# A change to a kernel

A Trainium2 kernel in raw Bass. Each change is traced through the code before it is run; then its result is given, and at the end why.

## The inputs

From the reference program:

~~~python
D_MODEL = 1024
BATCH = 1
SEQ = 256
DEPTH = 2
N_MIXERS = 2
N_A = (DEPTH + 1) // 2
N_B = DEPTH // 2
SSM_EXPAND = 2
D_INNER = SSM_EXPAND * D_MODEL
SSM_HEAD_DIM = 64
SSM_HEADS = D_INNER // SSM_HEAD_DIM
SSM_GROUPS = 8
SSM_HPG = SSM_HEADS // SSM_GROUPS
SSM_STATE = 128
CONV_K = 4
CONV_DIM = D_INNER + 2 * SSM_GROUPS * SSM_STATE
SSM_IN_DIM = D_INNER + CONV_DIM + SSM_HEADS
NORM_GROUP = D_INNER // SSM_GROUPS
CHUNK = 128
DT_MIN = 0.001
DT_MAX = 0.1
MLA_HEADS = 16
Q_LORA = 384
KV_LORA = 256
QK_NOPE = 64
QK_ROPE = 32
V_DIM = 64
QK_DIM = QK_NOPE + QK_ROPE
MLA_IN_DIM = Q_LORA + KV_LORA + QK_ROPE
ROPE_THETA = 10000.0
Q_BLOCK = 128
D_FF = 2816
EPS = 1e-6
N_A_LAYERS = DEPTH // 2
N_B_LAYERS = DEPTH - N_A_LAYERS
CONV_WIDTH = 3
N_HEADS = 8
HEAD_DIM = 64
ATT_WIDTH = N_HEADS * HEAD_DIM
RMS_EPS = 1e-6
_drawn_inputs = setup_inputs
def setup_inputs(seed=0):
    out = dict(first_inputs(seed))
    for name, value in second_inputs(seed + 1).items():
        if name != "x":
            out[name + "_2"] = value
    return out
def setup_inputs(seed=0):
    import zlib
    import numpy as np
    out = dict(_drawn_inputs(seed))
    spreads = {}
    factors = {'mla_q_a_norm': 7.234,
     'mla_kv_a_norm': 4.603,
     'mla_q_norm': 7.662,
     'mla_k_norm': 7.533,
     'norm_a_2': 3.686,
     'norm_kv_2': 8.0,
     'norm_b_2': 8.0,
     'norm_f_2': 2.858}
    for name, (base, spread) in spreads.items():
        noise = np.random.default_rng([zlib.crc32(name.encode()), seed]).standard_normal(out[name].shape)
        drawn = base * np.exp(spread * noise) if base else spread * noise
        out[name] = __import__('jax').numpy.asarray(drawn.astype(out[name].dtype))
    for name, factor in factors.items():
        out[name] = (out[name] * factor).astype(out[name].dtype)
    return out
~~~

## The kernel

This version passes the check below. Parts that the changes do not touch are left out, as marked.

~~~python
from contextlib import ExitStack
import numpy as np
import concourse.bass as bass
from concourse import mybir
P = 128
T = 256
TB = T // P
D = 1024
KD = D // P
FF = 2816
KF = FF // P
CW = 256
NC = FF // CW
UNIT = 2048
FIRST = UNIT // 2
RING = 4
DI = 2048
G, R, HP = 8, 4, 64
NH = G * R
# ... lines 20 to 22 left out
QK = NOPE + ROPE
# ... lines 24 to 37 left out
PHASES = ["ffn0", "mamba", "ffn1", "ffn2", "mla", "ffn3", "conv", "stick"]
SSM_NORM, CQ_NORM, NORM_A, NORM_KV, NORM_B = (2 * P + n for n in (32, 48, 53, 61, 69))
# ... lines 40 to 55 left out
def weight_norm(u):
    def first(name):
# ... lines 58 to 113 left out
    for name, first in (("y", 13), ("decay", 12), ("state", 13)):
# ... lines 115 to 118 left out
    last = range(n_u - deep, n_u)
# ... lines 120 to 122 left out
        self.unit = self.split = self.turn = self.high = 0
        self.pair = 0
        self.gate = self.norm = self.sums = self.scaled = 0
# ... lines 126 to 130 left out
def program(nc, t, out):
# ... lines 132 to 135 left out
    with ctx:
        def sem(name):
            return ctx.enter_context(nc.semaphore(name))
        def sb(name, shape, dt=F32):
            return ctx.enter_context(nc.sbuf_tensor(name, shape, dt))
        def overlaid(*specs):
            with ExitStack() as inner:
                return [inner.enter_context(nc.sbuf_tensor(*s)) for s in specs]
        decay_rows = nc.dram_tensor("decay_rows", (NH, T), F32).ap()
        raw = sb("raw", [P, RING, UNIT])
# ... lines 146 to 152 stand in the diff
        ident = sb("ident", [P, P])
        upto = sb("upto", [P, P])
        from_ = sb("from_", [P, P])
        future = sb("future", [P, P])
        ones = sb("ones", [P, P])
        ident_b = sb("ident_b", [P, P], BF16)
        causal_b = sb("causal_b", [P, P], BF16)
        strict_b = sb("strict_b", [P, P], BF16)
        cols = sb("cols", [P, 4, P])
        minus_half = sb("minus_half", [P, NH])
# ... lines 163 to 168 stand in the diff
        d_skip = sb("d_skip", [P, NH])
        q_gain = sb("q_gain", [P, QK])
        k_gain = sb("k_gain", [P, QK])
        gcols = sb("gcols", [P, 2])
        pos_i = sb("pos_i", [P, TB], I32)
        pos = sb("pos", [P, TB])
        inv_freq = sb("inv_freq", [P, HALF])
# ... lines 176 to 179 left out
        hT_hi, hT_lo = overlaid(("hT_hi", [P, KF, T], F32R), ("hT_lo", [P, KF, T], F32R))
# ... lines 181 to 188 left out
        zr1, _, zn0, zr0, _, zn1 = overlaid(
# ... lines 190 to 194 left out
        sg, h, junk, xn = overlaid(("sg", [P, TB, CW], F32), ("h", [P, TB, CW], F32),
                                   ("junk", [P, D], F32), ("xn", [P, TB, D], F32))
        (sz, _, ys, xsT, off, dtv, dta, dte, dt, ea, dA, nacs, eacs, dend, gss, gms, grs, sz0) = overlaid(
            ("sz", [P, TB, 512], F32), ("_junk", [P, D], F32), ("ys", [P, TB, DI], F32),
            ("xsT", [P, 4, T], F32), ("off", [P, GW], F32), ("dtv", [P, TB, NH], F32), ("dta", [P, TB, NH], F32),
            ("dte", [P, TB, NH], F32), ("dt", [P, TB, NH], F32), ("ea", [P, NH], F32),
            ("dA", [P, TB, NH], F32), ("nacs", [P, TB, NH], F32),
            ("eacs", [P, NH], F32), ("dend", [P, NH], F32), ("gss", [P, TB, G], F32),
# ... lines 203 to 210 left out
        (_, pm, _, pT) = overlaid(
            ("_kv", [P, TB, MH, NOPE + VD + 1], F32), ("pm", [P, 3, 512], F32),
            ("_q1", [P, MH, QK], F32), ("pT", [P, 2, 512], F32))
        (c_sb, g_sb, v_sb, y_sb, _, ct, ft) = overlaid(
            ("c_sb", [P, T], F32), ("g_sb", [P, T], F32), ("v_sb", [P, T], F32), ("y_sb", [P, T], F32),
            ("_xn2", [P, D + TB * D], F32), ("ct", [P, TB, 512], F32), ("ft", [P, 4, T], F32))
# ... lines 217 to 222 stand in the diff
            ("_junk2", [P, 2 * D], F32), ("rows", [P, 4, P], F32),
            ("causal", [P, P], F32), ("strict", [P, P], F32))
        sb("region_g", [P, 9024])
        def psum(name, n):
            return ctx.enter_context(nc.psum_tensor(name, [P, n, 512], F32))
        acc = psum("acc", 4)
        tr = psum("tr", 2)
        aux = psum("aux", 2)
# ... lines 231 to 233 left out
        raw_landed = [sem(f"raw_landed{i}") for i in range(RING)]
        hi_ready = sem("hi_ready")
        lo_ready = sem("lo_ready")
        unit_used = sem("unit_used")
        half_done = sem("half_done")
        acc_read = [sem(f"acc_read{i}") for i in range(4)]
        turned = sem("turned")
        turn_hi = sem("turn_hi")
        tr_read = [sem(f"tr_read{i}") for i in range(2)]
        x_landed = [[sem(f"x_landed{b}{half}") for half in range(2)] for b in range(TB)]
        norms_landed = sem("norms_landed")
        rows_landed = sem("rows_landed")
        cols_ready = sem("cols_ready")
        cols_turned = sem("cols_turned")
        small_landed = sem("small_landed")
# ... lines 249 to 254 stand in the diff
        gain_landed = sem("gain_landed")
        columns_done = sem("columns_done")
        pool_chain = sem("pool_chain")
        dve_chain = sem("dve_chain")
# ... lines 259 to 317 left out
        def bank(p, b):
            return acc[:, 2 * (p % 2) + b, :]
        def acc_done(eng, p, b, more=0):
            if p < 0:
                return
            eng.wait_ge(acc_read[2 * (p % 2) + b], p // 2 + 1 + more)
        def acc_free(inst, p, b, n=1):
            inst.then_inc(acc_read[2 * (p % 2) + b], n)
        def turn_done(eng, k, more=0):
            eng.wait_ge(tr_read[k % 2], k // 2 + 1 + more)
        def turn_free(inst, k):
            inst.then_inc(tr_read[k % 2], 1)
# ... lines 330 to 345 left out
        def heads(ap, n):
            return ap.rearrange("p (r l) -> p r l", r=n)
        row_parts = [
# ... lines 349 to 368 left out
        row_tiles = [(0, 48), (1, 128), (2, NORM_B + 8 - 2 * P), (3, 24)]
        @block.sync
        def _(sp):
            c = Place()
            def load_rows(part, landed):
                at, count, src = part
# ... lines 375 to 387 left out
            def down_unit(f, u, k0):
                dst = raw[:, u % RING, :].rearrange("p (k n) -> p k n", k=2)
                src = matrix(t["ffn_w_down"][f // 2, f % 2])[:, bass.ds(k0, 2), :]
# ... lines 391 to 395 left out
            def ffn(f):
# ... lines 397 to 426 left out
            def whole(w, k_tiles, per, c0, width):
                for k in range(0, k_tiles, per):
                    dst = raw[:, c.unit % RING, 0:per * width].rearrange("p (k n) -> p k n", k=per)
                    src = matrix(w)[:, k:k + per, c0:c0 + width]
# ... lines 431 to 441 left out
            def mla():
# ... lines 443 to 467 left out
            sp.dma_start(f_gain[:], across(t["norm_f_2"], D)).then_inc(f_landed, 16)
# ... lines 469 to 475 left out
        def _(pe):
            c = Place()
            def product(o, lh, ll, rh, rl, start, stop, skip=False):
                pe.matmul(o, lh, rh, start=start, stop=False, skip_group_check=skip)
                pe.matmul(o, lh, rl, start=False, stop=False, skip_group_check=skip)
                return pe.matmul(o, ll, rh, start=False, stop=stop, skip_group_check=skip)
            def claim(p, b, more=0):
                acc_done(pe, p - 2, b, more)
            def claim_turn(k, more=0):
                if k >= 2:
                    turn_done(pe, k - 2, more)
            def turn(blocks, k, more=0):
                claim_turn(k, more)
                for at, src in blocks:
                    n = src.free_size()
                    last = pe.transpose(tr[0:n, k % 2, at:at + P], src, ident[:])
                last.then_inc(turned, 1)
            def input_turn(name, tb, half):
                src = x if unscaled(name) else xn
# ... lines 495 to 517 left out
            def scaled_step(quarter, between=lambda: None):
# ... lines 519 to 528 left out
                turn_done(pe, k + 2)
                quarter(0, 1)
                quarter(1, 1)
                turn_done(pe, k + 3)
# ... lines 533 to 539 stand in the diff
                    pe.wait_ge(lo_ready, u + 1 + lap)
                stride = stride or width
                for kk in range(nk):
# ... lines 543 to 549 stand in the diff
                    last.then_inc(unit_used, 1)
                elif mark:
                    last.then_inc(mark, 1)
            def feature_unit(u, p, k0, source=(xT_hi, xT_lo), s0=0):
                pe.wait_ge(lo_ready, u + 1)
                for kk in range(4):
                    k = k0 + kk
# ... lines 557 to 562 left out
                last.then_inc(unit_used, 1)
            def feature_tile(u, p, k0, ft, done=False):
                pe.wait_ge(lo_ready, u + 1)
# ... lines 566 to 570 left out
                if done:
                    last.then_inc(unit_used, 1)
            def sum_units(source, k_tiles, ready, middle=lambda: None):
# ... lines 574 to 576 left out
                def part(n, tb):
                    u = u0 + n
                    ts = slice(tb * P, (tb + 1) * P)
                    if tb == 0:
                        pe.wait_ge(lo_ready, u + 1)
# ... lines 582 to 594 left out
                    if tb:
                        last.then_inc(unit_used, 1)
# ... lines 597 to 609 left out
                if c.next == "end":
                    for nh in range(2):
                        claim(p + 1, nh)
                        for k in range(k_tiles):
                            at = k % 2 * D + nh * 512
                            w = slice(at, at + 512)
                            last = product(bank(p + 1, nh), source[0][:, k, P:T], source[1][:, k, P:T],
                                           w_hi[:, (u0 + k // 2) % RING, w], w_lo[:, (u0 + k // 2) % RING, w],
                                           k == 0, k == k_tiles - 1)
# ... lines 619 to 633 stand in the diff
                    piece(0, 0, 1)
                    input_turn(c.name, 0, 1)
                    piece(0, 1, 0)
                    input_turn(c.name, 1, 1)
                    piece(0, 1, 1)
                    turn_done(pe, k + 2)
                    piece(1, 0, 0)
                    turn_done(pe, k + 3)
                    piece(1, 0, 1)
                    piece(1, 1, 0)
                    piece(1, 1, 1)
# ... lines 645 to 670 stand in the diff
                def gate_part(quarter, tb):
                    half, second = quarter // 2, quarter % 2
                    token_unit(c.unit + half, c.pair, 2 * quarter, 2, KD, 512, tbs=(tb,), at=FIRST * second,
                               done=tb == 1 and second == 1)
                def dt_part(tb):
                    claim(c.pair + 1, tb)
                    if tb == 0:
                        pe.wait_ge(lo_ready, c.unit + 3)
                    slot, ts = (c.unit + 2) % RING, slice(tb * P, (tb + 1) * P)
# ... lines 680 to 683 left out
                    if tb:
                        last.then_inc(unit_used, 1)
# ... lines 686 to 694 left out
                def small(n, only=None):
                    for name, g in mamba_slots(n):
# ... lines 697 to 699 left out
                        if name == "dt":
# ... lines 701 to 705 left out
                            last.then_inc(turned, 1)
                            c.turn += 1
                        elif name == "acs":
# ... lines 709 to 717 left out
                            pe.matmul(end, upto[:], dA[:, 0, :], start=False, stop=True, skip_group_check=True)\
                                .then_inc(turned, 1)
# ... lines 720 to 733 left out
                        elif name == "cb":
# ... lines 735 to 739 left out
                            if g < G:
                                if g == 0:
                                    pe.wait_ge(conv_done, 4)
                                for tb in range(TB):
                                    ts = slice(tb * P, (tb + 1) * P)
# ... lines 745 to 793 left out
            def mla():
# ... lines 795 to 797 left out
                def block(u, s, tb, k0, nk, first, last, width, source, at=0, stride=None):
# ... lines 799 to 802 left out
                    stride = stride or width
                    ts = slice(tb * P, (tb + 1) * P)
# ... lines 805 to 818 left out
                def token_turn(kind, tb, quad):
                    src, scaled = {"q": (q_tok, q_scaled), "k": (k_tok, k_scaled)}[kind]
# ... lines 821 to 990 left out
            def stick():
# ... lines 992 to 1070 left out
                def values(j):
# ... lines 1072 to 1080 left out
                    for kb in range(2):
                        for hd in (2 * j, 2 * j + 1):
                            at = 64 * (hd % 2)
                            w = zr[hd // 4][:, hd % 4, :]
                            last = pe.matmul(bank(pv, j % 2)[at:at + 64, kb * P:T], s_v[:, kb, 64 * hd:64 * hd + 64],
                                             w[:, T:] if kb else w[:, 0:T], start=kb == 0, stop=kb == 1,
                                             skip_group_check=True)
# ... lines 1088 to 1102 left out
            def turn_rows(n, count):
                pe.transpose(aux[:, n == 0, n % 4 * P:n % 4 * P + count], rows[0:count, n, :],
                             ident[0:count, 0:count]).then_inc(cols_turned, 1)
# ... lines 1106 to 1122 left out
        def _(act):
# ... lines 1124 to 1129 left out
            def split(u, lap=None):
                n = cols_of_unit[u]
                if lap is None:
                    act.wait_ge(raw_landed[u % RING], landed[u])
                    if u >= RING:
                        act.wait_ge(unit_used, u - RING + 1)
                else:
                    act.wait_ge(raw_landed[u % RING], lap * (32 // RING) + landed[u])
                    act.wait_ge(unit_used, lap + (u - RING + 1))
                norm = weight_norm(u)
                if norm is None:
                    inst = act.activation(w_hi[:, u % RING, 0:n], raw[:, u % RING, 0:n], ACT.Copy)
                else:
                    for a, b, n in norm:
                        inst = act.activation(w_hi[:, u % RING, a:b], raw[:, u % RING, a:b], ACT.Copy, scale=col(n))
                inst.then_inc(hi_ready, 1)
            def split_to(u):
                while c.split < min(u, n_units):
                    split(c.split)
                    c.split += 1
            def high(dst, at, k, scale, last):
# ... lines 1151 to 1153 left out
            def split_first(u, part):
# ... lines 1155 to 1159 left out
                for half in range(n):
                    at = slice(part * FIRST + half * FIRST // n, part * FIRST + (half + 1) * FIRST // n)
                    act.activation(w_hi[:, u, at], raw[:, u, at], ACT.Copy).then_inc(hi_ready if part else first_hi, 1)
                c.split = u + part
            def first_high(tb, half):
                act.wait_ge(turned, c.turn + 1)
# ... lines 1166 to 1176 left out
            def input_high(tb):
                for half in range(2):
                    act.wait_ge(turned, c.turn + 1)
                    if not unscaled(c.name):
                        act.activation(xT_hi[:, 4 * half:4 * half + 4, tb * P:(tb + 1) * P],
                                       heads(tr[:, c.turn % 2, :], 4), ACT.Copy).then_inc(turn_hi, 1)
# ... lines 1183 to 1225 left out
            def sums(k_tiles):
                c.unit += k_tiles // 2
                c.pair += 2
                split_to(c.unit + (1 if c.next in SCALED else 2))
            def ffn(f):
                u0, p0 = c.unit, c.pair
                layer_input() if u0 else opening()
# ... lines 1233 to 1259 stand in the diff
                sums(KF)
            def mamba():
                layer_input()
                split_to(c.unit + 5)
                act.wait_ge(unit_used, c.unit + 2)
                for tb in range(TB):
                    acc_free(act.activation(sz0[:, tb, :], bank(c.pair, tb), ACT.Silu), c.pair, tb)
                for tb in range(TB):
                    if tb:
                        act.wait_ge(unit_used, c.unit + 3)
# ... lines 1270 to 1288 left out
                def small(n):
# ... lines 1290 to 1293 left out
                    for name, g, k in sorted(slots, key=lambda slot: slot[0] != "decay"):
                        if name == "acs":
                            act.wait_ge(turned, k + 1)
                            act.activation(eacs[:], tr[:, k % 2, NH:2 * NH], ACT.Exp)
                            act.activation(dend[:], tr[:, k % 2, (TB + 1) * P:(TB + 1) * P + NH], ACT.Exp, scale=-1.0)
                            sums = tr[:, k % 2, 0:TB * NH].rearrange("p (b n) -> p b n", b=TB)
# ... lines 1300 to 1303 left out
                        elif name == "btok":
                            act.wait_ge(turned, k + 1)
                            turn_free(act.activation(Btok[:, 4 * g:4 * g + 4, :].rearrange("p g n -> p (g n)"),
                                                     tr[:, k % 2, :], ACT.Copy), k)
                        elif name == "xs":
                            act.wait_ge(turned, k + 1)
                            turn_free(act.activation(ys[:, 0, 512 * g:512 * (g + 1)], tr[:, k % 2, :], ACT.Copy), k)
                            act.wait_ge(xs_made, g + 1)
                            act.activation(ys[:, 1, 512 * g:512 * (g + 1)], aux[:, 1, :], ACT.Copy).then_inc(xs_read, 1)
# ... lines 1313 to 1323 left out
                        elif name == "state":
                            act.wait_ge(state_made, g + 1)
                            act.activation(state[:], aux[:, 0, 0:GW], ACT.Copy).then_inc(state_read, 1)
                            if g + 3 < G:
                                act.wait_ge(turned, ky[0] + 1)
                                sum_rows(g + 3)
                        elif name == "g":
                            for tb in range(TB):
                                act.wait_ge(turned, k + tb + 1)
# ... lines 1333 to 1401 left out
            def mla():
# ... lines 1403 to 1407 left out
                def read_proj(tb, part):
                    p, b = mla_bank(2 * tb + part)
                    at, width = ((0, 512), (512, 160))[part]
# ... lines 1411 to 1414 left out
                    acc_free(act.activation(proj[:, tb, at:at + width], bank(p0 + p, b)[:, 0:width], ACT.Copy,
                                            scale=rstd[:, tb:tb + 1]), p0 + p, b)
# ... lines 1417 to 1677 left out
        def _(dve):
            c = Place()
            linked = [0]
            def note(inst):
                linked[0] += 1
                inst.then_inc(dve_chain, 1)
                return linked[0]
            def link(inst):
                dve.wait_ge(dve_chain, note(inst))
            def split(u, lap=0):
                n = cols_of_unit[u]
                dve.wait_ge(hi_ready, u + 1 + lap)
                norm = weight_norm(u)
                if norm is None:
                    inst = dve.tensor_tensor(w_lo[:, u % RING, 0:n], raw[:, u % RING, 0:n],
                                             w_hi[:, u % RING, 0:n].bitcast(F32), ALU.subtract)
                else:
                    for a, b, n in norm:
                        inst = dve.scalar_tensor_tensor(w_lo[:, u % RING, a:b], raw[:, u % RING, a:b], col(n),
                                                        w_hi[:, u % RING, a:b].bitcast(F32), ALU.mult, ALU.subtract)
                inst.then_inc(lo_ready, 1)
            def split_to(u):
                while c.split < min(u, n_units):
                    split(c.split)
                    c.split += 1
            def split_half(u, half):
# ... lines 1704 to 1707 left out
                if half:
                    inst.then_inc(lo_ready, 1)
# ... lines 1710 to 1715 left out
            def input_low(name, tb, halves=(0, 1)):
                for half in halves:
                    c.high += 1
                    dve.wait_ge(turn_hi, c.high)
# ... lines 1720 to 1761 left out
            def last_sums(scale):
                for n, (tb, nh) in enumerate(((0, 0), (0, 1), (1, 0), (1, 1))):
                    if tb:
                        dve.wait_ge(last_half, nh + 1)
                    else:
                        dve.wait_ge(half_done, c.sums)
                    xs = x[:, tb, 512 * nh:512 * (nh + 1)]
# ... lines 1769 to 1772 left out
            def sums(k_tiles, scale):
                c.unit += k_tiles // 2
                split_to(c.unit + (1 if c.next in SCALED else 2))
                c.sums += 1
                if c.sums == 1:
                    for landed_x in x_landed[0] + x_landed[1]:
# ... lines 1779 to 1785 stand in the diff
                else:
                    dve.wait_ge(half_done, c.sums)
                    add(0, 0)
                    add(0, 1)
                    if c.next in SCALED:
                        scale_input(c.next, 0)
                        split_to(c.unit + 2)
                        input_low(c.next, 0, (0,))
                        c.pieces += 1
                        dve.wait_ge(columns_done, c.pieces)
                        add(1, 0)
                        dve.wait_ge(unit_used, c.unit)
                        add(1, 1)
                        input_low(c.next, 0, (1,))
                    else:
                        input_low(c.next, 0)
                        dve.wait_ge(unit_used, c.unit)
                        add(1, 0)
                        add(1, 1)
                c.pair += 2
            def ffn(f):
                u0, p0 = c.unit, c.pair
                layer_input() if u0 else opening()
# ... lines 1809 to 1844 stand in the diff
                c.pair += 2
                p0, u0 = c.pair, c.unit
                split_to(u0 + 3)
                def time_steps(k):
                    dve.wait_ge(turned, k + 1)
                    dve.wait_ge(small_landed, SMALLS)
                    inst = dve.tensor_tensor(dtv[:], tr[:, k % 2, 0:TB * NH].rearrange("p (b n) -> p b n", b=TB),
# ... lines 1852 to 1861 left out
                def small(n, conv_step=None):
                    for name, g in mamba_slots(n):
# ... lines 1864 to 1867 left out
                        elif name == "cb":
                            cb_turn[0] = k
                            dve.wait_ge(turned, k + 1)
# ... lines 1871 to 1879 left out
                            elif g >= 2:
                                dve.wait_ge(dve_chain, note(inst))
                            if g >= 2:
                                v = ys[:, 1, (g - 2) * GW:(g - 1) * GW]
                                dve.tensor_tensor(v, v, off[:], ALU.add).then_inc(y_done, 1)
# ... lines 1885 to 1897 left out
                        elif name == "y":
                            dve.wait_ge(turned, k + 1)
# ... lines 1900 to 1912 left out
                        elif name == "g":
                            for tb in range(TB):
                                c.high += 1
                                dve.wait_ge(turn_hi, c.high)
# ... lines 1917 to 1938 left out
                def gate(j):
                    dve.wait_ge(y_done, 2 * j + 2)
                    for tb in range(TB):
                        acc_done(dve, p0 + 7 + j if j else p0 - 2, tb)
                        v = ys[:, tb, 512 * j:512 * (j + 1)]
                        dve.tensor_tensor(v, v, (sz if j else sz0)[:, tb, :], ALU.mult).then_inc(z_done, 1)
# ... lines 1945 to 1974 left out
            def mla():
# ... lines 1976 to 2058 left out
                def residual(tb):
                    p = p0 + SUM_PAIR[tb]
                    for nh in range(2):
                        xs = x[:, tb, 512 * nh:512 * (nh + 1)]
# ... lines 2063 to 2173 left out
            def stick():
                layer_input()
                for n in range(3):
                    split_to(c.unit + 4)
                    c.unit += 2
                    dve.wait_ge(unit_used, c.unit)
# ... lines 2180 to 2189 left out
                def soft(two):
# ... lines 2191 to 2194 left out
                    dve.tensor_tensor(dst, dst, ln, ALU.add).then_inc(zl_ready, 1)
# ... lines 2196 to 2210 left out
                for j in range(SH // 2):
# ... lines 2212 to 2219 left out
                    inst = dve.tensor_tensor(xT_lo[:, j, :], og[:, j % 2, :], xT_hi[:, j, :].bitcast(F32), ALU.subtract)
                    if j < 2:
                        inst.then_inc(oT_lo_ready, 1)
                    else:
                        acc_free(inst, pv, j % 2)
                c.pair += SH // 4
                sums(AW // P, 1.0)
            def copy_columns(n, count):
                dve.wait_ge(cols_turned, n + 1)
                dve.tensor_copy(cols[:, n, 0:count], aux[:, n == 0, n % 4 * P:n % 4 * P + count]).then_inc(cols_ready, 1)
            def rotation():
                dve.wait_ge(small_landed, SMALLS)
                dve.wait_ge(consts, 9)
                link(dve.tensor_copy(pos[:], pos_i[:]))
                for tb in range(TB):
                    link(dve.tensor_scalar(angle[:, tb, :], inv_freq[:], pos[:, tb:tb + 1], None, ALU.mult))
                link(dve.tensor_scalar(wraps[:], angle[:], 1.0 / (2.0 * np.pi), WHOLE, ALU.mult, ALU.add))
                link(dve.tensor_scalar(wraps[:], wraps[:], -WHOLE, None, ALU.add))
# ... lines 2238 to 2245 left out
            def split_first(u, part):
# ... lines 2247 to 2254 left out
                inst.then_inc(lo_ready if part else first_lo, 1)
                c.split = u + part
            def first_low(tb, half):
                c.high += 1
                dve.wait_ge(turn_hi, c.high)
# ... lines 2260 to 2275 left out
        def _(pool):
# ... lines 2277 to 2297 left out
            def small_loads():
                for dst, src, n in ((dt_bias, t["ssm_dt_bias"][0], NH), (a_log, t["ssm_a_log"][0], NH),
                                    (d_skip, t["ssm_d"][0], NH), (q_gain, t["mla_q_norm"][0], QK),
                                    (k_gain, t["mla_k_norm"][0], QK)):
                    pool.dma_start(dst[:], across(src, n)).then_inc(small_landed, 16)
# ... lines 2303 to 2323 left out
            def mamba():
# ... lines 2325 to 2356 left out
                def gated_norm(j):
                    pool.wait_ge(z_squared, j + 1)
                    gs = (slice(None), slice(None), slice(2 * j, 2 * j + 2))
# ... lines 2360 to 2369 left out
                    if n >= 18 and n < 21:
                        gated_norm(n - 18)
# ... lines 2372 to 2378 stand in the diff
                g2 = q_gain[:, NOPE + HALF:].unsqueeze(1).to_broadcast([P, TB, HALF])
                for table, at, v, w in ((rope_a, 0, cos, g1), (rope_a, HALF, cos, g2),
# ... lines 2381 to 2439 left out
            run = {"mamba": mamba, "mla": mla, "conv": short_conv, "stick": stick}
            for name in c.layers():
                if name[:3] == "ffn":
# ... lines 2443 to 2449 stand in the diff
       "ssm_conv_b", "ssm_dt_bias", "ssm_a_log", "ssm_d", "ssm_norm_w", "ssm_w_out", "mla_w_in",
       "mla_q_a_norm", "mla_kv_a_norm", "mla_w_q_b", "mla_w_kv_b", "mla_q_norm", "mla_k_norm", "mla_w_out",
# ... lines 2452 to 2466 left out
~~~

## The check

Each version is built for the chip and then run in the instruction-level simulator with its race detector on. The run must end, and the outputs must be finite and agree with the reference within bounds. A version can fail by a data race, a semaphore race, a deadlock, NaN or inf, wrong values, a read of memory that it has not written, or a refusal by the build. The simulator fills memory that was never written with NaN and refuses most reads of bytes that still belong to an earlier tile.

## Change 1, to the kernel above

~~~diff
--- before.py
+++ after.py
@@ -146,7 +146,8 @@
         w_hi = sb("w_hi", [P, RING, UNIT], F32R)
         w_lo = sb("w_lo", [P, RING, UNIT], F32R)
         x = sb("x", [P, TB, D])
-        xT_hi, xT_lo = overlaid(("xT_hi", [P, KD, T], F32R), ("xT_lo", [P, KD, T], F32R))
+        (xT,) = overlaid(("xT", [P, 2, KD, T], F32R))
+        xT_hi, xT_lo = xT[:, 0], xT[:, 1]
         _, t1, _, t2 = overlaid(("_x1", [P, 5 * T], F32), ("t1", [P, 512], F32), ("_x2", [P, 6 * T], F32),
                                 ("t2", [P, 512], F32))
         sb("region_x", [P, 2 * KD * T])
@@ -163,6 +164,7 @@
         square_sum = sb("square_sum", [P, TB + 2])
         mean_square = sb("mean_square", [P, TB])
         rstd = sb("rstd", [P, TB])
+        half_rstd = sb("half_rstd", [P, 4, TB])
         newton, rot = overlaid(("newton", [P, 2, MH], F32), ("rot", [P, 4, HALF], F32))
         dt_bias = sb("dt_bias", [P, NH])
         a_log = sb("a_log", [P, NH])
@@ -217,6 +219,8 @@
         (s_kT, _, s_v, s_qT, s_g, og) = overlaid(
             ("s_kT", [P, 4, T], F32), ("_xn", [P, D + TB * D], F32), ("s_v", [P, TB, AW], F32),
             ("s_qT", [P, 4, T], F32), ("s_g", [P, 4, T], F32), ("og", [P, 2, T], F32))
+        _, gs, rB, gb, ub = overlaid(("_f1", [P, 4 * D], F32), ("gs", [P, 2, T], F32), ("rB", [P, T], F32),
+                                ("gb", [P, 2, T], F32), ("ub", [P, 2, T], F32))
         (f_gain,) = overlaid(("f_gain", [P, D], F32))
         _, in_gain = overlaid(("_g1", [P, 6 * D], F32), ("in_gain", [P, D], F32))
         (_, rows, causal, strict) = overlaid(
@@ -249,6 +253,12 @@
         consts = sem("consts")
         masks_ready = sem("masks_ready")
         gated = sem("gated")
+        gate_copied = sem("gate_copied")
+        up_copied = sem("up_copied")
+        gate_scaled = sem("gate_scaled")
+        hidden_made = sem("hidden_made")
+        hidden_done = sem("hidden_done")
+        aux_read = [sem(f"aux_read{b}") for b in range(2)]
         squared = sem("squared")
         rstd_ready = sem("rstd_ready")
         xn_ready = sem("xn_ready")
@@ -533,7 +543,7 @@
                 quarter(2, 1)
                 quarter(3, 1)
             def token_unit(u, p, k0, nk, kt, width, lap=0, tbs=(0, 1), source=(xT_hi, xT_lo), at=0, done=True, mark=None,
-                           stride=None, first=0):
+                           stride=None, first=0, spare=False):
                 if first:
                     pe.wait_ge(first_lo, first)
                 else:
@@ -543,7 +553,8 @@
                     for tb in tbs:
                         ts = slice(tb * P, (tb + 1) * P)
                         w = slice(kk * stride + at, kk * stride + at + width)
-                        last = product(bank(p, tb)[:, 0:width], source[0][:, k0 + kk, ts], source[1][:, k0 + kk, ts],
+                        o = aux[:, tb, :] if spare else bank(p, tb)
+                        last = product(o[:, 0:width], source[0][:, k0 + kk, ts], source[1][:, k0 + kk, ts],
                                        w_hi[:, u % RING, w], w_lo[:, u % RING, w],
                                        k0 + kk == 0, k0 + kk == kt - 1)
                 if done:
@@ -619,15 +630,17 @@
                         last.then_inc(last_half, 1)
             def ffn(f):
                 u0, p0 = c.unit, c.pair
-                claim(p0, 0)
-                claim(p0, 1)
+                a0 = 6 * f
+                if f:
+                    for tb in range(TB):
+                        pe.wait_ge(aux_read[tb], a0)
                 def first_part(half, tb):
-                    token_unit(u0 + half, p0, 4 * half, 4, KD, 512, tbs=(tb,), done=tb == 1)
+                    token_unit(u0 + half, p0, 4 * half, 4, KD, 512, tbs=(tb,), done=tb == 1, spare=True)
                 if u0 == 0:
                     k = c.turn - 2
                     def piece(u, part, tb):
                         token_unit(u, p0, 4 * u + 2 * part, 2, KD, 512, tbs=(tb,), done=part == 1 and tb == 1,
-                                   at=FIRST * part, first=0 if part else u + 1)
+                                   at=FIRST * part, first=0 if part else u + 1, spare=True)
                     turn_done(pe, k)
                     piece(0, 0, 0)
                     turn_done(pe, k + 1)
@@ -645,26 +658,65 @@
                 else:
                     first_step(first_part)
                 k0 = c.turn
-                def h_turn(k, lap=0):
-                    for tb in range(TB):
-                        acc_done(pe, p0 + (k - k0), tb, lap)
-                    turn([(ft * T + tb * P, h[:, tb, ft * P:(ft + 1) * P])
-                          for ft in range(2) for tb in range(TB)], k, lap)
-                with pe.Fori(0, NC // 2) as i:
-                    for j in range(2):
-                        u, p = u0 + 2 + 2 * j, p0 + 1 + j
-                        for b in range(TB):
-                            claim(p, b, i)
-                        token_unit(u, p, 0, 4, KD, 512, lap=4 * i)
-                        h_turn(k0 + j, i)
-                        token_unit(u + 1, p, 4, 4, KD, 512, lap=4 * i)
-                c.unit, c.pair, c.turn = u0 + 2 * NC, p0 + NC, k0 + NC
-                if f == 0:
-                    pe.wait_ge(rows_landed, 16 * (len(row_parts) - 1))
-                    for tile in row_tiles[1:]:
-                        turn_rows(*tile)
-                sum_units((hT_hi, hT_lo), KF, lambda n: turn_done(pe, k0 + n),
-                          middle=lambda: h_turn(k0 + NC - 1))
+                def chunk_half(u, k_first, gate_bank, up_bank, lap, marks=False):
+                    pe.wait_ge(lo_ready, u + 1 + lap)
+                    for kk in range(4):
+                        k = k_first + kk
+                        for g, bank_of in enumerate((gate_bank, up_bank)):
+                            for ft in range(2):
+                                w = slice(kk * 512 + g * CW + ft * P, kk * 512 + g * CW + ft * P + P)
+                                o = bank_of(ft)
+                                pe.matmul(heads(o, 2), w_hi[:, u % RING, w], xT[:, :, k, :], start=k == 0, stop=False,
+                                          skip_group_check=True)
+                                last = pe.matmul(o[:, 0:T], w_lo[:, u % RING, w], xT[:, 0, k, :], start=False,
+                                                 stop=k == KD - 1, skip_group_check=True)
+                                if marks and g == 0 and kk == 3:
+                                    last.then_inc(turned, 1)
+                    last.then_inc(unit_used, 1)
+                def acc_half(half, lap):
+                    chunk_half(u0 + 2 + half, 4 * half, lambda ft: bank(p0, ft), lambda ft: bank(p0 + 1, ft), 4 * lap)
+                def claim_acc(lap):
+                    for p in (p0, p0 + 1):
+                        for b in range(2):
+                            claim(p, b, lap)
+                def spare_chunk(lap):
+                    for b in range(2):
+                        claim_turn(k0 + 2 + (b - k0) % 2, lap)
+                        pe.wait_ge(aux_read[b], a0 + 1 + lap)
+                    for half in range(2):
+                        chunk_half(u0 + 4 + half, 4 * half, lambda ft: tr[:, ft, :], lambda ft: aux[:, ft, :], 4 * lap,
+                                   marks=half == 1)
+                claim_acc(0)
+                acc_half(0, 0)
+                for tb in range(TB):
+                    pe.wait_ge(aux_read[tb], a0 + 1)
+                turn([(ft * T + tb * P, h[:, tb, ft * P:(ft + 1) * P]) for ft in range(2) for tb in range(TB)], k0)
+                claim_turn(k0 + 1)
+                for tb in range(TB):
+                    last = pe.matmul(tr[:, (k0 + 1) % 2, tb * P:(tb + 1) * P], rstd[:, tb:tb + 1].to_broadcast([P, P]),
+                                     ident[:], start=True, stop=True)
+                last.then_inc(turned, 1)
+                acc_half(1, 0)
+                spare_chunk(0)
+                with pe.Fori(1, NC // 2) as i:
+                    claim_acc(i)
+                    acc_half(0, i)
+                    acc_half(1, i)
+                    spare_chunk(i)
+                c.unit, c.pair, c.turn = u0 + 2 * NC, p0 + NC - 1, k0 + NC + 1
+                def last_rows():
+                    if f == 0:
+                        pe.wait_ge(rows_landed, 16 * (len(row_parts) - 1))
+                        for b in range(2):
+                            pe.wait_ge(aux_read[b], a0 + 6)
+                        for tile in row_tiles[1:]:
+                            turn_rows(*tile)
+                def hidden_ready(n):
+                    if n:
+                        pe.wait_ge(hidden_done, 10 * f + n)
+                    else:
+                        turn_done(pe, k0)
+                sum_units((hT_hi, hT_lo), KF, hidden_ready, middle=last_rows)
             def mamba():
                 pe.wait_ge(consts, 9)
                 pe.wait_ge(masks_ready, 1)
@@ -1233,27 +1285,28 @@
                 k0 = c.turn
                 split_to(u0 + 4)
                 act.wait_ge(rstd_ready, c.norm)
-                def gate(n, lap=0):
-                    act.wait_ge(unit_used, lap * 4 + (u0 + 2 * n + 2))
-                    for tb in range(TB):
-                        act.activation(sg[:, tb, :], bank(p0 + n, tb)[:, 0:CW], ACT.Silu,
-                                       scale=rstd[:, tb:tb + 1]).then_inc(gated, 1)
-                def hidden_high(n, at, lap=0):
-                    k = k0 + n
-                    act.wait_ge(turned, lap * 2 + (k + 1))
-                    act.activation(hT_hi[:, bass.ds(at, 2), :].rearrange("p f t -> p (f t)"), tr[:, k % 2, :],
-                                   ACT.Copy).then_inc(turn_hi, 1)
+                act.wait_ge(unit_used, u0 + 2)
+                for tb in range(TB):
+                    act.activation(sg[:, tb, :], aux[:, tb, 0:CW], ACT.Silu, scale=rstd[:, tb:tb + 1]).then_inc(gated, 1)
+                split_to(u0 + 6)
+                act.wait_ge(turned, k0 + 1)
+                act.activation(hT_hi[:, 0:2, :].rearrange("p f t -> p (f t)"), tr[:, k0 % 2, :], ACT.Copy)\
+                    .then_inc(turn_hi, 1)
+                act.wait_ge(turned, k0 + 2)
+                turn_free(act.activation(rB[:], tr[:, (k0 + 1) % 2, 0:T], ACT.Copy), k0 + 1)
                 with act.Fori(0, NC // 2) as i:
                     for j in range(2):
-                        gate(j, i)
-                        for v in range(2):
-                            split(u0 + 4 + 2 * j + v, 4 * i)
-                        hidden_high(j, i * 4 + 2 * j, i)
-                c.split = u0 + 2 * NC + 2
-                gate(NC - 1)
-                split_to(u0 + 2 * NC + 4)
-                hidden_high(NC - 1, 2 * (NC - 1))
-                c.unit, c.pair, c.turn = u0 + 2 * NC, p0 + NC, k0 + NC
+                        act.wait_ge(unit_used, i * 4 + (u0 + 2 * j + 4))
+                        act.activation(gb[:], (tr if j else acc[:, 2 * (p0 % 2):2 * (p0 % 2) + 2, :])[:, :, T:2 * T], ACT.Copy)                            .then_inc(gate_copied, 1)
+                        act.activation(ub[:], (aux if j else acc[:, 2 - 2 * (p0 % 2):4 - 2 * (p0 % 2), :])[:, :, T:2 * T], ACT.Copy)                            .then_inc(up_copied, 1)
+                        split(u0 + 6 + 2 * j, 4 * i)
+                        act.wait_ge(gate_scaled, i * 2 + (10 * f + j + 1))
+                        act.activation(sg[:], gs[:], ACT.Silu).then_inc(gated, 1)
+                        split(u0 + 7 + 2 * j, 4 * i)
+                        act.wait_ge(hidden_made, i * 2 + (10 * f + j + 1))
+                        act.activation(hT_hi[:, bass.ds(i * 4 + (2 + 2 * j), 2), :], h[:], ACT.Copy).then_inc(turn_hi, 1)
+                c.split = u0 + 2 * NC + 4
+                c.unit, c.pair, c.turn = u0 + 2 * NC, p0 + NC - 1, k0 + NC + 1
                 if f == 0:
                     rotation()
                     act.wait_ge(cols_ready, len(row_tiles))
@@ -1779,7 +1832,8 @@
                         dve.wait_ge(landed_x, 16)
                 def add(tb, nh):
                     xs = x[:, tb, 512 * nh:512 * (nh + 1)]
-                    acc_free(dve.scalar_tensor_tensor(xs, bank(c.pair + tb, nh), scale, xs, ALU.mult, ALU.add),
+                    by = scale if isinstance(scale, float) else scale[:, tb:tb + 1]
+                    acc_free(dve.scalar_tensor_tensor(xs, bank(c.pair + tb, nh), by, xs, ALU.mult, ALU.add),
                              c.pair + tb, nh)
                 if c.next == "end":
                     last_sums(scale)
@@ -1809,36 +1863,67 @@
                 k0, h0, g0 = c.turn, c.high, c.gate
                 split_to(u0 + 4)
                 dve.wait_ge(rstd_ready, 2 * c.norm)
-                def hidden(n, lap=0):
-                    for tb in range(TB):
-                        dve.wait_ge(gated, lap * 4 + (g0 + 2 * n + tb + 1))
-                        acc_free(dve.scalar_tensor_tensor(h[:, tb, :], bank(p0 + n, tb)[:, CW:2 * CW],
-                                                          rstd[:, tb:tb + 1], sg[:, tb, :], ALU.mult, ALU.mult),
-                                 p0 + n, tb)
-                def hidden_low(n, at, lap=0):
-                    k = k0 + n
-                    dve.wait_ge(turn_hi, lap * 2 + (h0 + n + 1))
-                    turn_free(dve.tensor_tensor(
-                        hT_lo[:, bass.ds(at, 2), :].rearrange("p f t -> p (f t)"), tr[:, k % 2, :],
-                        hT_hi[:, bass.ds(at, 2), :].rearrange("p f t -> p (f t)").bitcast(F32), ALU.subtract), k)
+                halved = note(dve.tensor_scalar(half_rstd[:, f, :], rstd[:], 0.5, None, ALU.mult))
+                for tb in range(TB):
+                    dve.wait_ge(gated, g0 + tb + 1)
+                    dve.tensor_tensor(h[:, tb, :], aux[:, tb, CW:2 * CW], sg[:, tb, :], ALU.mult)\
+                        .then_inc(aux_read[tb], 1)
+                split_to(u0 + 6)
+                dve.wait_ge(turn_hi, h0 + 1)
+                turn_free(dve.tensor_tensor(hT_lo[:, 0:2, :].rearrange("p f t -> p (f t)"), tr[:, k0 % 2, :],
+                                            hT_hi[:, 0:2, :].rearrange("p f t -> p (f t)").bitcast(F32),
+                                            ALU.subtract), k0)
+                turn_done(dve, k0)
+                turn_done(dve, k0 + 1)
+                a0 = 6 * f
+                def add_halves(o, src, other):
+                    return dve.tensor_tensor(o, src[:, 0:T], other, ALU.add)
                 with dve.Fori(0, NC // 2) as i:
                     for j in range(2):
-                        hidden(j, i)
-                        for v in range(2):
-                            split(u0 + 4 + 2 * j + v, 4 * i)
-                        hidden_low(j, i * 4 + 2 * j, i)
-                c.split = u0 + 2 * NC + 2
-                hidden(NC - 1)
-                split_to(u0 + 2 * NC + 4)
-                hidden_low(NC - 1, 2 * (NC - 1))
-                c.unit, c.pair, c.turn = u0 + 2 * NC, p0 + NC, k0 + NC
-                c.high, c.gate = h0 + NC, g0 + 2 * NC
+                        dve.wait_ge(gate_copied, i * 2 + (10 * f + j + 1))
+                        for ft in range(2):
+                            inst = add_halves(gs[:, ft, :], tr[:, ft, :] if j else bank(p0, ft), gb[:, ft, :])
+                            if j:
+                                inst.then_inc(tr_read[ft], 1)
+                            else:
+                                acc_free(inst, p0, ft)
+                        dve.wait_ge(up_copied, i * 2 + (10 * f + j + 1))
+                        for ft in range(2):
+                            inst = add_halves(h[:, ft, :], aux[:, ft, :] if j else bank(p0 + 1, ft), ub[:, ft, :])
+                            if j:
+                                inst.then_inc(aux_read[ft], 1)
+                            else:
+                                acc_free(inst, p0 + 1, ft)
+                        for ft in range(2):
+                            if j:
+                                turn_done(dve, k0 + 2 + (ft - k0) % 2, i)
+                            else:
+                                acc_done(dve, p0, ft, i)
+                        dve.tensor_tensor(gs[:], gs[:], rB[:].unsqueeze(1).to_broadcast([P, 2, T]), ALU.mult)\
+                            .then_inc(gate_scaled, 1)
+                        split(u0 + 6 + 2 * j, 4 * i)
+                        for ft in range(2):
+                            if j:
+                                dve.wait_ge(aux_read[ft], i + (a0 + 2))
+                            else:
+                                acc_done(dve, p0 + 1, ft, i)
+                        dve.wait_ge(gated, i * 2 + (g0 + 3 + j))
+                        dve.tensor_tensor(h[:], h[:], sg[:], ALU.mult).then_inc(hidden_made, 1)
+                        split(u0 + 7 + 2 * j, 4 * i)
+                        dve.wait_ge(turn_hi, i * 2 + (h0 + 2 + j))
+                        at = (slice(None), bass.ds(i * 4 + (2 + 2 * j), 2), slice(None))
+                        dve.tensor_tensor(hT_lo[at], h[:], hT_hi[at].bitcast(F32), ALU.subtract).then_inc(hidden_done, 1)
+                        dve.wait_ge(hidden_done, i * 2 + (10 * f + j + 1))
+                c.split = u0 + 2 * NC + 4
+                c.unit, c.pair, c.turn = u0 + 2 * NC, p0 + NC - 1, k0 + NC + 1
+                c.high, c.gate = h0 + NC, g0 + 2 + NC - 1
                 if f == 0:
                     for tile in row_tiles[1:]:
                         copy_columns(*tile)
                     rotation()
                     dve.wait_ge(cols_ready, len(row_tiles))
-                sums(KF, 0.5)
+                dve.wait_ge(dve_chain, halved)
+                sums(KF, half_rstd[:, f, :])
             def mamba():
                 layer_input()
                 c.unit += 3
@@ -2372,7 +2457,7 @@
                 gated_norm(3)
             def mla():
                 norm()
-                p0 = sum({"ffn": NC + 2, "mam": 15}[name[:3]] for name in PHASES[:PHASES.index("mla")])
+                p0 = sum({"ffn": NC + 1, "mam": 15}[name[:3]] for name in PHASES[:PHASES.index("mla")])
                 pool.wait_ge(small_landed, SMALLS)
                 pool.wait_ge(rope_act, 1)
                 g1 = q_gain[:, NOPE:NOPE + HALF].unsqueeze(1).to_broadcast([P, TB, HALF])
@@ -2443,7 +2528,7 @@
                     norm()
                     if name == "ffn0":
                         small_loads()
-                    c.turn += 4 + NC
+                    c.turn += 5 + NC
                 else:
                     run[name]()
 INS = ["x", "positions", "norm_w", "ffn_w_gate", "ffn_w_up", "ffn_w_down", "ssm_w_in", "ssm_conv_w",
~~~

### Trace

1. Inventory of the diff.
- `xT` [P,2,KD,T] replaces two tensors; `xT_hi`, `xT_lo` become slices.
- `half_rstd` [P,4,TB] is new; `gs, rB, gb, ub` are overlaid behind `_f1`.
- New semaphores: `gate_copied`, `up_copied`, `gate_scaled`, `hidden_made`, `hidden_done`, `aux_read[2]`.
- `token_unit` gains `spare`, writing `aux`.
- PE `ffn`: chunk 0 goes to `aux`, a turn plus an rstd broadcast to `tr`, then five laps of one chunk in `acc` and one in `tr`/`aux`; rows turn in `middle`.
- ACT and DVE `ffn` are rewritten to match; the residual scale becomes per token.
- Pool: pairs per ffn are NC+1, turns 5+NC.

2. Layout. `xT` takes 2*8*256*4 = 16384 bytes, hi first and lo 8192 later, as before. `_f1` is 16384 bytes, exactly sg 2048 + h 2048 + junk 4096 + xn 8192. gs is 16384..18432, rB ..19456, gb ..21504, ub ..23552. `in_gain` starts at 6*D*4 = 24576, and `f_gain` ends at 4096, so neither meets them. The s_kT group in the same series of overlays is 30720 bytes, so the extent is larger than 23552. Mamba's `ys` (8192..24576) does overlap gs. Its last use feeds mamba's output turns, and PE reaches ffn1 only after those. `half_rstd` adds 32 bytes.

3. Arithmetic. `pe.matmul(heads(o, 2), w_hi[...], xT[:, :, k, :], ...)` streams 2*256 = 512 columns into one 2 KiB bank: w_hi·x_hi in 0:T, w_hi·x_lo in T:2T. The w_lo·x_hi matmul adds into 0:T with start=False. Only the first matmul at k==0 has start, and both halves' bits are then set. `add_halves` sums the halves. Features lie on partitions and tokens on columns, so the gate needs rstd by column: out[m,n] = sum_k rstd[k]·ident[k,n] = rstd[n], which is `rB`. The second block's start clears bits in that bank but no data, and nothing accumulates after it. The up factor is postponed: `h` is up·silu, and the residual uses 0.5·rstd per token. Chunk 0 drops rstd from its up product too. All eleven chunks agree.

4. Is T:2T never closed by a stop a fault? Those matmuls carry `skip_group_check=True`, and `values` in the passing version also stops only P:T of a group begun over 0:T. On the chip, the Trainium skill's PSUM page says `last_mm` has no observable effect.

5. Does PE read rstd in time? DVE waits `rstd_ready, 2 * c.norm` before its aux multiply; PE waits `aux_read[tb], a0 + 1` before the broadcast. That orders it. The same wait covers `h` before the transpose.

6. Unit counts. Chunk 0 uses u0, u0+1. Lap i uses u0+2+4i, +3 in acc and u0+4+4i, +5 in the spare banks; lap 4 ends at u0+21, 22 units. ACT waits `unit_used` i*4+u0+4 for j=0 and i*4+u0+6 for j=1: both exact. Splits: `split_to(u0+6)`, then u0+6+2j and u0+7+2j with 4i, ending at u0+25, so `c.split = u0+26` is right. Units u0+22..25 are down units split inside the loop. The old loop already split u0+22 and 23 that way with 32 counts per slot, so down units land 32 as well. The final unit u0+25 waits unit_used u0+22, given by the last spare chunk.

7. Turn counts. `turned`: k0, k0+1, then two marks per spare chunk, 12 in all = NC+1. tr_read: k0 by DVE, k0+1 by ACT, then one each per spare. `k0+2+(b-k0)%2` has parity b, so the claim in lap 0 waits for k0 or k0+1, in lap 1 for one more. Could ACT's and DVE's increments of one tr_read meet a wait in either order? `turn_done(dve, k0 + 1)` makes DVE wait for ACT's first.

8. Acc claims in ffn0. `self.pair = 0`, so p0=0. `claim(0, b, i)` and `claim(1, b, i)` reach `if p < 0: return` for every lap. Lap 1 therefore has no acc_read wait at all. Is bank 0..3 protected otherwise? `chunk_half` first waits lo_ready u0+3+4i; for i=1 that is u0+7, raised by `split(u0 + 6 + 2 * j, 4 * i)` of lap 0, j=0. DVE issues this split after all four acc adds, and they follow gate_copied and up_copied, so ACT's reads are finished too. DVE is strict FIFO by the Trainium skill, and the norm branch of `split` already signs several instructions by the last one. Lap 4 waits u0+19, from lap 3's split, in the same place. The void claims are harmless.

9. Acc claims with odd p0. ffn1: p0 = 12+15 = 27. Bank pair 1 has 13 earlier frees, and DVE waits 14+i; pair 0 has 14, and waits 15+i. ACT's slices give acc 2:4 for gate and 0:2 for up, matching. After ten pairs `c.pair = p0+10`, plus two for sums: NC+1, as Pool has it.

10. Aux. Increments per bank: 1 + 5 = 6, a0 = 6f. Spare lap i waits a0+1+i. For f=0, does chunk 0 overwrite `aux[:, 1]` while row tile 0 is still read there? The first piece waits `turn_done(pe, k)`, which follows the first low half on DVE; the opening's exact place of `copy_columns` is left out, but that input's scaling depends on those columns. Mamba's aux readers (`state`, `xs`) feed y and hence its output before ffn1. Mla's are left out.

11. SBUF reuse in one step. DVE writes gs, ACT reads it (gated), and DVE waits gated before the next gs write. gb and ub are rewritten by ACT only after hidden_made, later than the adds. h: the add is waited through aux_read or acc_done, the product by hidden_made to turn_hi, the subtraction by the closing hidden_done wait. sg: the next Silu waits gate_scaled, later in DVE's queue than the old sg read. rB is read after turn_done(k0+1). PSUM: ACT reads up banks while DVE reads gate banks, different banks.

12. Counts: gated 2+10 = 12 = `2 + NC - 1`; turn_hi 1+10 = NC; hidden_done 10 per f, with PE waiting 10f+n, n to 10. hT indices reach i*4+4 = 20, pair 20,21 of 22.

13. Does moving the row turns hang? DVE waits cols_turned before `sums`, with four down units already split. The old `middle` also had to run before unit five, since the old DVE split that one only after hidden_low. last_rows waits aux_read 6, given inside the loop. `rows` overlaps xn, but the xn writes in sums come after DVE's wait on the turned columns.

14. `half_rstd[:, f, :]`: f up to 3, and `dve.wait_ge(dve_chain, halved)` precedes sums. Stick ends the list with a float scale, so `last_sums` never receives the table.

15. Weighing: no fault found. The riskiest access is PE's rewrite of acc in ffn0's later laps, closed by `pe.wait_ge(lo_ready, u + 1 + lap)`. Remaining doubt lies in left-out parts: parity of pairs in mla, aux use there, and the opening. The forecast is a pass.

Verdict before the run: it passes the check (chance of passing: 77 in 100).

### Result

The version failed with a data race.

~~~text
PsumBankConflict: PSUM bank conflict (core 0): DVE READ(aux) and the earlier PE WRITE(aux) both use PSUM bank 6, partitions 0-31, and nothing orders them: the earlier instruction is PE instruction #739 and engine DVE is only synchronized with PE instructions through #738.
Prior Instruction I-1313 :  PE Matmult out=[dt.float32@aux_set+256:[[1024, 128], [1, 77]]] in=[dt.float32@ident_set:[[128, 77], [1, 77]], dt.float32@rows_set+256:[[512, 77], [1, 128]]] start_tensor_calc=True stop_tensor_calc=True is_transpose=True tile_size=(128, 128) tile_position=(0, 0)  update:S[cols_turned]++1
Current Instruction I-9134 : DVE TensorCopy wait:S[cols_turned]>=2 out=[dt.float32@cols_set+128:[[512, 128], [1, 128]]] in=[dt.float32@aux_set+128:[[1024, 128], [1, 128]]]  update:S[cols_ready]++1
~~~

## Trying a fix

The message pairs two row tiles in bank 6. PE #739 writes tile 2 (`aux_set+256`, 77 rows); DVE's `copy_columns` reads tile 1 at `aux_set+128` after `cols_turned` >= 2, which tile 1's turn, #738, satisfies. `turn_rows` puts tiles 1, 2 and 3 all in `aux[:, 0]`, so disjoint columns give no protection. Before the change, PE turned these rows ahead of `h_turn(k0 + NC - 1)`, and DVE's last `hidden_low` waited for that turn. The change moved the rows to `middle=last_rows` and removed that turn, leaving only n+1 waits. A repair must put all three turns before the first copy. Waiting on DVE for `len(row_tiles)` does so, without making PE stop for each copy. Tile 0 uses bank 7, apart from this burst.

~~~diff
--- before.py
+++ after.py
@@ -1919,4 +1919,5 @@
                 c.high, c.gate = h0 + NC, g0 + 2 + NC - 1
                 if f == 0:
+                    dve.wait_ge(cols_turned, len(row_tiles))
                     for tile in row_tiles[1:]:
                         copy_columns(*tile)
~~~

`cols_turned` reaches 4 only after tile 3's turn, so all PE writes of the burst precede DVE's reads. The tile 3 copy already needed 4, and PE's `last_rows` waits for no copy of these tiles, so no new circular wait appears. No count or space changes. The remaining risk is a second fault hidden behind this one, likely in left-out aux users of mamba or mla, or in later pair parity; a pass is still favoured. Chance of passing: 76 in 100.

The patched version passed the check.

The run confirms that the added wait ends the race and deadlocks nothing; the patched version was not run on a chip. It cures the fault and keeps the change. It gives up only the overlap of the copies with the later turns. "A repair must put all three turns before the first copy" is too strong: PE could wait for each copy's `cols_ready` before the next turn. The risk named in mamba and mla was a guess at left-out lines.

## Why change 1 failed

The deciding rule is on the Trainium skill's PSUM page: two engines must not access one bank × 32-partition quadrant at the same time, even at disjoint columns. Before the change, DVE's last `hidden_low` protected these copies, because PE matmuls complete in program order. The page reports `PSUM_COLLISION` and wrong reads on trn2, so a run on a chip could go wrong when the two overlap; this kernel was not run on one.

The trace in hindsight. Step 13 went wrong. It asked whether moving the row turns hangs and whether `rows` is safe from the `xn` writes, and noted "DVE waits cols_turned before `sums`", without asking which count each copy waits for or which bank each tile uses. `n == 0` as bank index, the `row_tiles` list and `n + 1` in `copy_columns` are all printed. The removed `hidden_low(NC - 1, ...)` and `middle=lambda: h_turn(k0 + NC - 1)` show the ordering that went away.

Step 13's finding that the move does not hang is borne out by the patched version. Its order for `xn` does not touch this pair. Step 10 looked at tile 0 in `aux[:, 1]` and never at the three tiles in `aux[:, 0]`. Step 11 compared PSUM banks only between ACT and DVE inside the loop. Step 15 then named the `acc` rewrite as the riskiest access; the wait that it cites for that rewrite stands on recount. The counts in steps 6, 7, 9 and 12 also stand.

To carry over. When a change removes or moves the last PE instruction that another engine waited for, recheck every remaining per-item wait between them: if several items share a PSUM bank and a 32-partition quadrant of it, a wait for item n alone does not keep PE's write of item n+1 out of them while item n is read.
